# A change to a kernel

A Trainium2 kernel in raw Bass. Each change is traced through the code before it is run; then its result is given, and at the end why.

## The inputs

From the reference program:

~~~python
D_MODEL = 2048
BATCH = 1
SEQ = 256
DEPTH = 2
CHUNK = 64
N_MIXERS = 2
N_ATTN_LAYERS = (DEPTH + 1) // 2
N_CONV_LAYERS = DEPTH // 2
HEAD_DIM = 64
N_Q_HEADS = D_MODEL // HEAD_DIM
N_KV_HEADS = 8
GROUPS = N_Q_HEADS // N_KV_HEADS
WINDOW = 128
WINDOW_CHUNKS = WINDOW // CHUNK
ROPE_THETA = 500000.0
ROT_DIM = HEAD_DIM // 4
ROT_HALF = ROT_DIM // 2
CONV_WIDTH = 31
D_FF = 5632
FFN_CONV_WIDTH = 3
LN_EPS = 1e-5
ALPHA = (2.0 * DEPTH) ** 0.25
BETA = (8.0 * DEPTH) ** -0.25
kernel_name = "hybrid_swa_sink_conformer_convffn_deepnorm"
_drawn_inputs = setup_inputs
def setup_inputs(seed: int = 0) -> dict:
    key = jax.random.key(seed)
    ks = jax.random.split(key, 20)
    f32 = jnp.float32
    d, hd = D_MODEL, N_Q_HEADS * HEAD_DIM
    kvd = N_KV_HEADS * HEAD_DIM
    def nrm(k, shape, scale):
        return jax.random.normal(k, shape, f32) * scale
    return {
        "x": jax.random.normal(ks[0], (BATCH, SEQ, d), f32),
        "attn_wq": nrm(ks[1], (N_ATTN_LAYERS, d, hd), d ** -0.5),
        "attn_wk": nrm(ks[2], (N_ATTN_LAYERS, d, kvd), d ** -0.5),
        "attn_wv": nrm(ks[3], (N_ATTN_LAYERS, d, kvd), d ** -0.5 * BETA),
        "attn_wo": nrm(ks[4], (N_ATTN_LAYERS, hd, d), hd ** -0.5 * BETA),
        "attn_sinks": nrm(ks[5], (N_ATTN_LAYERS, N_Q_HEADS), 0.5),
        "conv_w_in": nrm(ks[6], (N_CONV_LAYERS, d, 2 * d), d ** -0.5),
        "conv_dw": nrm(ks[7], (N_CONV_LAYERS, CONV_WIDTH, d), CONV_WIDTH ** -0.5),
        "conv_norm_g": 1.0 + nrm(ks[8], (N_CONV_LAYERS, d), 0.02),
        "conv_norm_b": nrm(ks[9], (N_CONV_LAYERS, d), 0.02),
        "conv_w_out": nrm(ks[10], (N_CONV_LAYERS, d, d), d ** -0.5 * BETA),
        "ffn_w_up": nrm(ks[11], (DEPTH, d, 2 * D_FF), d ** -0.5),
        "ffn_dw": nrm(ks[12], (DEPTH, FFN_CONV_WIDTH, 2 * D_FF), FFN_CONV_WIDTH ** -0.5),
        "ffn_w_down": nrm(ks[13], (DEPTH, D_FF, d), D_FF ** -0.5 * BETA),
        "norm_g": 1.0 + nrm(ks[14], (DEPTH, 2, d), 0.02),
        "norm_b": nrm(ks[15], (DEPTH, 2, d), 0.02),
    }
def setup_inputs(seed=0):
    import zlib
    import numpy as np
    out = dict(_drawn_inputs(seed))
    spreads = {}
    factors = {'attn_sinks': 199.414,
     'conv_norm_g': 69.848,
     'conv_norm_b': 67.961,
     'attn_wq': 3.494,
     'attn_wk': 3.481,
     'attn_wv': 2.712,
     'attn_wo': 2.69}
    for name, (base, spread) in spreads.items():
        noise = np.random.default_rng([zlib.crc32(name.encode()), seed]).standard_normal(out[name].shape)
        drawn = base * np.exp(spread * noise) if base else spread * noise
        out[name] = __import__('jax').numpy.asarray(drawn.astype(out[name].dtype))
    for name, factor in factors.items():
        out[name] = (out[name] * factor).astype(out[name].dtype)
    return out
~~~

## The kernel

This version passes the check below. Parts that the changes do not touch are left out, as marked.

~~~python
from contextlib import ExitStack
import numpy as np
import concourse.bass as bass
from concourse import mybir
ACT = mybir.ActivationFunctionType
ALU = mybir.AluOpType
AX = mybir.AxisListType
F32 = mybir.dt.float32
F32R = mybir.dt.float32r
P = 128
T = 256
TT = T // P
D = 2048
KD = D // P
F = 5632
KF = F // P
# ... lines 17 to 21 left out
CHUNK = 64
# ... lines 23 to 26 left out
DEPTH = 2
EPS = 1e-5
ALPHA = (2.0 * DEPTH) ** 0.25
SCALE = HD ** -0.5
BANK = 512
SBUF_START = 16512
RING = 4
CE = 1024
HALF = D // 2
AB = 4
BEGUN_TAPS = 2
ACT_TAPS = [4] * (D // P - 2) + [6, 6]
PE_TAPS = [0] * (D // P - 2) + [5, 12]
# ... lines 40 to 48 stand in the diff
for _name, _elements in (("wk", D * KVD), ("wv", D * KVD), ("wq", D * D), ("wo", D * D), ("up0", D * 2 * F),
                         ("down0", F * D), ("w_in", D * 2 * D), ("w_out", D * D), ("up1", D * 2 * F),
                         ("down1", F * D)):
    TURN[_name] = _t
    _t += _elements // (P * CE * RING)
TURNS = _t
def broadcast_rows(vector, n=P):
    return bass.AP(tensor=vector.tensor, offset=vector.offset, ap=[[0, n]] + [list(d) for d in vector.ap[1:]])
def trunk(nc, x_in, wq, wk, wv, wo, sinks, w_in, conv_dw, conv_g, conv_b, w_out, w_up, ffn_dw, w_down,
          norm_g, norm_b, rope, out):
    with ExitStack() as ctx:
        def sem(name):
            return ctx.enter_context(nc.semaphore(name))
# ... lines 62 to 73 left out
        XT_AT = place[0]
        xT = put("xT", [P, KD, 2 * T], F32R)
        HT_AT = place[0]
# ... lines 77 to 94 left out
        TURNED_AT = place[0]
# ... lines 96 to 102 left out
        rows = at("rows", [P, 2, D], F32, XT_AT)
# ... lines 104 to 128 left out
        forms = at("forms", [P, KF // 2 * 8, P], F32, HT_AT)
        forms_hi = at("forms_hi", [P, 2, 7, P], F32R, XT_AT + 16384)
        forms_lo = at("forms_lo", [P, 2, 7, P], F32R, XT_AT + 23552)
        sums = at("sums", [P, 3, BANK], F32, TURNED_AT)
# ... lines 133 to 138 left out
        ps = ctx.enter_context(nc.psum_tensor("ps", [P, 8, BANK], F32))
        raw_landed = [sem(f"raw_landed{s}") for s in range(RING)]
        hi_ready, lo_ready, chunks_done = sem("hi_ready"), sem("lo_ready"), sem("chunks_done")
# ... lines 142 to 149 left out
        rows_landed = [sem(f"rows_landed{i}") for i in range(4)]
# ... lines 151 to 158 left out
        def load(sp, turn, slot, sources):
            if not (isinstance(turn, int) and turn == 0):
                sp.wait_ge(lo_ready, turn * RING + (slot + 1 - RING))
            for i, source in enumerate(sources):
                to = raw[:, slot, i * (CE // 2):(i + 1) * (CE // 2)]
                if len(source.shape) == 3:
                    to = to.rearrange("p (a c) -> p a c", a=source.shape[1])
# ... lines 166 to 175 left out
        SPLIT = {}
        def splits(eng, turn, slots=range(RING)):
            for s in slots:
                (round_hi if eng is SPLIT["act"] else take_lo)(eng, turn, s)
        def split_turns(eng, first, n):
            if n == 1:
                splits(eng, first)
            elif n > 1:
                with eng.Fori(0, n) as r:
                    splits(eng, r + first)
        def rows_chunk(pe, turn, slot, src, parts, first, last, bank_free=None, bank_done=None, middle=None):
# ... lines 187 to 242 left out
        def form_pair(pe, l, h, r):
# ... lines 244 to 252 left out
            form_product(5, buffer, w_hi[:, 2, BANK:CE], w_lo[:, 2, BANK:CE], 1, False, False
                         ).then_inc(chunks_done, 1)
            pe.wait_ge(lo_ready, chunks + 4)
            form_product(1, buffer, w_hi[:, 3, 0:BANK], w_lo[:, 3, 0:BANK], 4, first, last)
            form_product(3, buffer, w_hi[:, 3, BANK:CE], w_lo[:, 3, BANK:CE], 6, first, last
                         ).then_inc(chunks_done, 1)
            pe.wait_ge(sums_split, h * N_FORMS + (n + 1))
            form_product(2, buffer, sums_hi[:, 0], sums_lo[:, 0], 7, first, last)
            form_product(4, buffer, sums_hi[:, 1], sums_lo[:, 1], 5, first, last)
            form_product(6, buffer, sums_hi[:, 2], sums_lo[:, 2], 2, False, False).then_inc(pair_done, 1)
# ... lines 263 to 278 left out
        def groups(pe, name, n_groups, before, start, hi, lo):
            def first_chunk(hi, lo):
# ... lines 281 to 291 left out
                mm.then_inc(chunks_done, 1)
            def group(pair, b, before=None):
                for j in range(KD // 2):
# ... lines 295 to 304 left out
                    for m in range(4):
                        for kk in range(2):
                            k = 2 * j + kk
                            bank = 4 * b + m
# ... lines 309 to 319 left out
                    mm.then_inc(chunks_done, 1)
# ... lines 321 to 337 left out
        def half_loads(sp, name, kt):
            with sp.Fori(0, 2) as h:
                for k in range(kt):
                    v = w_view[name]
                    load(sp, h * (kt // RING) + (TURN[name] + k // RING), k % RING,
                         [v[:, k, bass.ds(h * HALF + n * BANK, BANK)] for n in range(2)])
        def half_loads_k(sp, name, kt):
            with sp.Fori(0, 2) as h:
                with sp.Fori(0, kt // RING) as r:
                    for s in range(RING):
                        v = w_down[int(name[-1])]
# ... lines 349 to 359 stand in the diff
                self.bank_done = sem(f"bank_done{n}")
                self.summed = sem(f"summed{n}")
                self.stats = sem(f"stats{n}")
                self.small = sem(f"small{n}")
# ... lines 364 to 369 left out
        norms = [Norm(n) for n in range(4)]
        res = sem("residual")
# ... lines 372 to 381 left out
        ffn = [Group("_up0"), Group("_up1")]
        in_free = sem("in_free")
        formed = [sem(f"formed{l}") for l in range(DEPTH)]
# ... lines 385 to 391 stand in the diff
        diag_ready, pe_taps_done = sem("diag_ready"), sem("pe_taps_done")
        halves_made, part_sum, taps_begun = sem("halves_made"), sem("part_sum"), sem("taps_begun")
        products_made, products_added = sem("products_made"), sem("products_added")
        NT = 4 * FW
        def ffn_act(a, l, g, b, t0, as_forms):
            s = ffn[l]
            turn = g * 2 + t0
            a.wait_ge(chunks_done, (turn + 2) * RING)
            for side in range(2):
                a.wait_ge(s.free, g * 2 + (side + 1 + 2))
                nc.scalar.activation(cross[:, side], ps[:, 4 * b + 2 * side:4 * b + 2 * side + 2, T:2 * T],
                                     ACT.Copy).then_inc(s.cross, 1)
# ... lines 404 to 409 left out
            if not as_forms:
                a.wait_ge(s.gated, g + 2)
                nc.scalar.activation(hT[:, bass.ds(g * 2, 2), 0:T], up[:, 0], ACT.Copy).then_inc(s.hi, 1)
# ... lines 413 to 420 left out
        def ffn_dve(v, l, g, b, t0, as_forms):
# ... lines 422 to 429 left out
            for j in range(FW):
                for n, (side, m) in enumerate(tiles):
# ... lines 432 to 439 left out
                    else:
                        v.wait_ge(s.taps, g * NT + (4 * j - 2 + n))
                        nc.vector.scalar_tensor_tensor(
                            out=conv[:, side, m, j:T], in0=up[:, side, m, 0:T - j], scalar=tap,
                            in1=conv[:, side, m, j:T], op0=ALU.mult, op1=ALU.add).then_inc(s.taps, 1)
# ... lines 445 to 449 left out
            else:
                nc.vector.tensor_tensor(up[:, 0], act[:], conv[:, 1], ALU.mult).then_inc(s.gated, 1)
# ... lines 452 to 459 left out
        def make_forms(v, l, g, turn):
# ... lines 461 to 463 left out
            nc.vector.tensor_tensor(form(0, 2), act[:, :, 0:P], conv[:, 1, :, 0:P], ALU.mult).then_inc(s.hi, 1)
            nc.vector.tensor_tensor(form(6, 2), act[:, :, P:T], conv[:, 1, :, P:T], ALU.mult).then_inc(s.gated, 1)
# ... lines 466 to 468 left out
            nc.vector.tensor_tensor(form(2), form(7), form(6), ALU.subtract).then_inc(formed[l], 1)
            nc.vector.tensor_tensor(form(3), form(1), form(7), ALU.subtract)
            v.wait_ge(formed[l], g + (-2 * FORMS_FROM))
            nc.vector.tensor_tensor(form(4), form(1), form(2), ALU.subtract).then_inc(formed[l], 1)
            v.wait_ge(formed[l], g + (1 - 2 * FORMS_FROM))
            nc.vector.tensor_tensor(form(5), form(0), form(4), ALU.subtract).then_inc(s.lo, 1)
# ... lines 475 to 500 left out
        def tile_glu(v, u):
            v.wait_ge(sigmoids, u + 1)
            v.wait_ge(chunks_done, (TURN["w_in"] + u + 1) * RING)
# ... lines 504 to 507 left out
        def tile_taps(v, u, between=None, ahead=None):
# ... lines 509 to 512 left out
            for j in range(n):
# ... lines 514 to 526 left out
                nc.vector.scalar_tensor_tensor(out=o if j == n - 1 else halves[i], in0=glu[:, u % 2, j:j + T],
                                               scalar=conv_taps[:, u, j:j + 1], in1=halves[i],
                                               op0=ALU.mult, op1=ALU.add).then_inc(taps, 1)
# ... lines 530 to 538 left out
        def bank_complete(v, s, name, kt, h, b):
            if b < 3:
                v.wait_ge(s.bank_done, 3 * h + b + 1)
            else:
                v.wait_ge(chunks_done, TURN[name] * RING + kt * (h + 1))
        def add_bank(v, n, name, kt, h, b):
            s = norms[n]
# ... lines 546 to 553 stand in the diff
                                           op0=ALU.mult, op1=ALU.add).then_inc(s.summed, 1)
        def stat(v, s, h, b):
            tok, c = b // 2, h * 2 + b % 2
            v.wait_ge(s.summed, 4 * h + b + 2)
            nc.vector.bn_stats(stats[:, tok, c, :], x[:, tok, c * BANK:(c + 1) * BANK]).then_inc(s.stats, 1)
        def deviation(v, s, tok, whole):
# ... lines 560 to 567 left out
            nc.vector.tensor_scalar(newton[:, 1, tok:tok + 1], y, y, var_eps[:, tok:tok + 1], ALU.mult, ALU.mult
# ... lines 569 to 576 left out
            else:
                nc.vector.tensor_scalar(rstd[:, 0, tok:tok + 1], newton[:, 1, tok:tok + 1], 3.0, y, ALU.subtract,
                                        ALU.mult).then_inc(s.small, 1)
# ... lines 580 to 585 left out
        def centre(v, n, tok, c, columns=slice(0, BANK)):
            cols = x[:, tok, c * BANK + columns.start:c * BANK + columns.stop]
            nc.vector.tensor_scalar(cols, cols, mv[:, tok, 0:1], rstd[:, 0, tok:tok + 1],
                                    ALU.subtract, ALU.mult).then_inc(norms[n].centred, 1)
        def shift_first(a, n):
            a.wait_ge(norms[n].small, TOK_STEPS)
            nc.scalar.activation(shift[:, 1:2], mv[:, 0, 0:1], ACT.Copy, scale=-1.0).then_inc(shift_made, 1)
            a.wait_ge(shift_made, 2 * n + 1)
            nc.scalar.activation(shift[:, 0:1], shift[:, 1:2], ACT.Copy, scale=rstd[:, 0, 0:1]).then_inc(shift_made, 1)
        def centre_first(a, n, c):
            a.wait_ge(shift_made, 2 * n + 2)
            cols = x[:, 0, c * BANK:(c + 1) * BANK]
# ... lines 598 to 621 left out
        def turn_job(pe, bank, j, toks=range(TT)):
# ... lines 623 to 628 left out
        def affine(eng, n, j, pair=range(2)):
            s = norms[n]
            eng.wait_ge(s.turned, j + 1)
            if j >= 2:
                eng.wait_ge(s.hi, j)
                eng.wait_ge(s.lo, j)
            for kk in pair:
# ... lines 636 to 638 left out
                to = turned[:, j % 2, kk]
                if j % 2:
                    nc.vector.tensor_scalar(to, src, gain, bias, ALU.mult, ALU.add).then_inc(s.affine_v, 1)
                else:
                    nc.scalar.activation(to, src, ACT.Identity, bias=bias, scale=gain).then_inc(s.affine_a, 1)
        def low(v, n, j, pair=slice(0, 2)):
# ... lines 645 to 650 left out
            nc.vector.tensor_tensor(xT[:, ks, T:2 * T], turned[:, j % 2, pair], hi, ALU.subtract).then_inc(s.lo, 1)
        def high(a, n, j, pair=slice(0, 2)):
            s = norms[n]
            a.wait_ge((s.affine_a, s.affine_v)[j % 2], 2 * (j // 2) + pair.stop)
            nc.scalar.activation(xT[:, 2 * j + pair.start:2 * j + pair.stop, 0:T], turned[:, j % 2, pair], ACT.Copy
                                 ).then_inc(s.hi, 1)
        def turn_act(a, n, between):
            a.wait_ge(norms[n].turned, 1)
            for k in range(2):
                nc.scalar.activation(xT[:, k, 0:T], ps[:, 4, k * T:(k + 1) * T], ACT.Identity,
                                     bias=norm_cols[:, 4 + n, k:k + 1], scale=norm_cols[:, n, k:k + 1]
                                     ).then_inc(norms[n].hi, 1)
            affine(a, n, 0)
            for j in range(1, KD // 2):
                if j % 2 == 0:
                    affine(a, n, j)
                high(a, n, j)
                between(j)
# ... lines 669 to 674 stand in the diff
                                               in1=rows[:, 0, c * BANK:(c + 1) * BANK], op0=ALU.mult, op1=ALU.mult
                                               ).then_inc(res, 1)
            for tok in range(TT):
                cols = x[:, tok, c * BANK:(c + 1) * BANK]
                v.wait_ge(res, n * 16 + 4 * c + tok + 1)
                nc.vector.tensor_tensor(cols, cols, rows[:, 1, c * BANK:(c + 1) * BANK], ALU.add
                                        ).then_inc(res, 1)
        def out_phase(eng, after_half, update=None):
            n = KD // RING
            for h in range(2):
                first = TURN["w_out"] + h * n
                if h == 1:
                    turn = first + 1
                    if update is not None:
                        for c in range(2, 4):
                            splits(eng, turn, [c - 2])
                            update(c)
                        splits(eng, turn, range(2, RING))
                        eng.wait_ge(res, 2 * 16)
                        turn += 1
                    split_turns(eng, turn, first + n - turn)
# ... lines 696 to 706 stand in the diff
            if i >= 1:
                a.wait_ge(pair_done, i)
            a.wait_ge(sums_made, 3 * (i + 1))
            nc.scalar.activation(sums_hi[:], sums[:], ACT.Copy).then_inc(sums_rounded, 1)
        def forms_dve(v, l, turn, r, i):
# ... lines 712 to 715 left out
            if i >= 1:
                v.wait_ge(sums_split, i)
            nc.vector.tensor_tensor(sums[:, 0], b11, b12, ALU.add).then_inc(sums_made, 1)
            nc.vector.tensor_tensor(b12, b12, b22, ALU.add).then_inc(column_sum, 1)
            v.wait_ge(sums_made, 3 * i + 1)
            nc.vector.tensor_tensor(sums[:, 1], sums[:, 0], b22, ALU.add).then_inc(sums_made, 1)
            v.wait_ge(sums_made, 3 * i + 2)
# ... lines 723 to 768 stand in the diff
        sc_done, mx_done, neg_max, sink_shift = sem("sc_done"), sem("mx_done"), sem("neg_max"), sem("sink_shift")
        exp_done, den_step, norm_done = sem("exp_done"), sem("den_step"), sem("norm_done")
        pT_turned, pT_ready, o_done, o_hi, o_lo = (sem("pT_turned"), sem("pT_ready"), sem("o_done"), sem("o_hi"),
                                                   sem("o_lo"))
# ... lines 773 to 776 left out
        CORE = TURN["wq"] * RING + KD
        def in_half(h, u):
            return HALF_UNITS * h <= u < HALF_UNITS * (h + 1)
        def slots(h):
            at_, found = 2, []
            for i in range(HALF_UNITS + (3, 2)[h]):
                n = 2 if h == 0 and i in (1, 3, 5) else 1
                found.append((HALF_UNITS * h + i, list(range(at_, at_ + n))))
                at_ += n
            return found
        HEADS = [TT * (k // 2 // 2 * 2) + TT + k // 2 % 2 + 1 if k % 2 == 0 else 0 for k in range(KD)]
        def rotate(v, view, tok, i, landed):
# ... lines 789 to 794 left out
            nc.vector.tensor_tensor(rot[:, 0, 0:h], view[:, :, 0:ROT], c, ALU.mult).then_inc(rot_step, 1)
# ... lines 796 to 820 left out
        def _(sp):
            def kv_load(name, j):
                load(sp, TURN[name] + j // RING, j % RING, [w_view[name][:, 2 * j + kk, :] for kk in range(2)])
            def x_load(i):
                for tok in range(TT):
                    cols = slice(i * BANK if i else T, (i + 1) * BANK)
                    sp.dma_start(x[:, tok, cols], x_in[0, tok * P:(tok + 1) * P, cols]).then_inc(x_landed[i], 16)
# ... lines 828 to 854 left out
        def _(pool):
# ... lines 856 to 871 left out
            pool.dma_start(sink[:], broadcast_rows(sinks)).then_inc(sink_landed, 16)
# ... lines 873 to 877 left out
            def first_low(n, name):
                turn = TURN[name]
                pool.wait_ge(lo_ready, turn * RING)
                for slot in range(2):
                    pool.wait_ge(hi_ready, turn * RING + slot + 1)
# ... lines 883 to 889 stand in the diff
            pool.wait_ge(lo_ready, (first + 1) * RING)
            def w_in_lows(turn, slots=range(RING)):
                for slot in slots:
                    pool.wait_ge(hi_ready, turn * RING + (slot + 1))
                    nc.gpsimd.tensor_tensor(w_lo[:, slot, :], raw[:, slot, :], w_hi[:, slot, :].bitcast(F32),
                                            ALU.subtract).then_inc(lo_ready, 1)
# ... lines 896 to 904 left out
            made, summed = 4 * (KD - 2), 2 * (KD - 2)
            for i in range(2):
# ... lines 907 to 910 left out
                pool.wait_ge(products_added, summed + 3 * i + 1)
                nc.gpsimd.tensor_tensor(products[:, 0:2], products[:, 0:2], products[:, 4:6], ALU.add
                                        ).then_inc(products_added, 1)
                pool.wait_ge(products_added, summed + 3 * i + 2)
                nc.gpsimd.tensor_tensor(added[:], products[:, 0], products[:, 1], ALU.add).then_inc(products_added, 1)
# ... lines 916 to 926 stand in the diff
                nc.gpsimd.tensor_tensor(x[:, 0, cols], x[:, 0, cols], rows[:, 0, cols], ALU.mult
                                        ).then_inc(first_gain, 1)
                pool.wait_ge(first_gain, c + 1)
                nc.gpsimd.tensor_tensor(x[:, 0, cols], x[:, 0, cols], rows[:, 1, cols], ALU.add
                                        ).then_inc(first_out, 1)
        @block.scalar
        def _(a):
            SPLIT["act"] = a
# ... lines 935 to 947 left out
            for t in range(2, TURN["wq"] + 1):
                if t == TURN["wq"]:
                    splits(a, t, range(RING - 1))
                    for tok in range(TT):
                        if tok == 0:
                            a.wait_ge(kv_bank_done, 2)
                        else:
                            a.wait_ge(chunks_done, TURN["wq"] * RING)
                        nc.scalar.activation(v_tok[:, tok], ps[:, 2 + tok, :], ACT.Copy).then_inc(v_copied, 1)
                    splits(a, t, [RING - 1])
                else:
                    splits(a, t)
                    if t == TURN["wv"]:
                        for tok in range(TT):
                            if tok == 0:
                                a.wait_ge(kv_bank_done, 1)
                            else:
                                a.wait_ge(chunks_done, TURN["wv"] * RING)
                            nc.scalar.activation(k_tok[:, tok], ps[:, tok, :], ACT.Copy).then_inc(copied, 1)
            splits(a, TURN["wq"] + 1)
            for i in range(TT):
                a.wait_ge(qk_turned, i + 1)
                nc.scalar.activation(kT[:, :, i * P:(i + 1) * P],
                                     ps[:, 4 + i, :].rearrange("p (g t) -> p g t", g=4), ACT.Copy).then_inc(qk_ready, 1)
            nc.scalar.preload_act_table(ACT.Exp)
            split_turns(a, TURN["wq"] + 2, 2)
            def q_out(h, b):
# ... lines 975 to 977 left out
                else:
                    a.wait_ge(chunks_done, TURN["wq"] * RING + KD * (h + 1))
                nc.scalar.activation(q_tok[:, tok, i].rearrange("p g e d -> p e g d"),
                                     ps[:, b, :].rearrange("p (e g d) -> p e g d", e=2, g=GR),
                                     ACT.Copy).then_inc(copied, 1)
# ... lines 983 to 1008 left out
            at_ = CORE
            for h in range(2):
# ... lines 1011 to 1019 left out
                at_ = start + 5
                for u, chunks in slots(h):
# ... lines 1022 to 1025 left out
                    his(at_, start + chunks[-1] + 4)
                    at_ = start + chunks[-1] + 4
            heads_out(len(UNITS) - 1)
            his(at_, CORE + 2 * KD)
            def between_hi(turn, n):
                def between(j):
                    if 1 <= j <= 2:
                        splits(a, turn, [j + 1])
                    elif 4 <= j < (5 if n == 1 else 3 + RING):
                        splits(a, turn + 1, [j - 4])
                return between
            def norm_act(n):
                def after(h, turn):
                    s = norms[n]
                    if h == 0:
                        splits(a, turn)
# ... lines 1042 to 1049 stand in the diff
                    if n < 3:
                        splits(a, turn, [0])
                    root(a, s.small, s.std, slice(0, 1), 1)
                    if n < 3:
# ... lines 1054 to 1057 left out
                    if n == 3:
                        a.wait_ge(first_known, 1)
                        for c in range(4):
                            cols = x[:, 0, c * BANK:(c + 1) * BANK]
                            nc.scalar.activation(cols, cols, ACT.Identity, bias=shift[:, 0:1],
                                                 scale=rstd[:, 0, 0:1]).then_inc(first_centred, 1)
                        root(a, s.small, s.std, slice(1, 2), TOK_STEPS + 1)
# ... lines 1065 to 1078 left out
            def ffn_phase(l):
# ... lines 1080 to 1082 left out
                for of, to in FORM_RANGES:
                    with a.Fori(of, to) as pair:
                        for b in range(2):
                            ffn_act(a, l, pair * 2 + b, b, t0, of == FORMS_FROM and b == 1)
            ffn_phase(0)
            down_phase(a, 0, norm_act(1))
            a.wait_ge(chunks_done, TURN["w_in"] * RING)
# ... lines 1090 to 1095 left out
                splits(a, TURN["w_in"] + u + 2, range(RING - 1))
            tile_sigmoid(a, KD - 1)
            tile_products(a, KD - 1)
            splits(a, TURN["w_out"], [RING - 1])
# ... lines 1100 to 1106 stand in the diff
                a.wait_ge(c_norm, i + 1)
                if i >= 2:
                    a.wait_ge(s_lo, i - 1)
                at_ = 2 * (i % 2)
# ... lines 1111 to 1113 left out
                for kk, k in enumerate(ks):
                    nc.scalar.activation(silu_out[:, at_ + kk], conv_out[:, k], ACT.Silu,
                                         bias=conv_cols[:, 1, k:k + 1], scale=conv_cols[:, 0, k:k + 1]
                                         ).then_inc(c_silu, 1)
                if i >= 2:
                    a.wait_ge(c_silu, ks[-1] + 1)
                    nc.scalar.activation(hT[:, ks[0]:ks[-1] + 1, 0:T], silu_out[:, at_:at_ + len(ks)], ACT.Copy
# ... lines 1121 to 1128 left out
        def _(v):
# ... lines 1130 to 1137 left out
            for j in range(KD // 2):
                v.wait_ge(x_hi, j + 1)
                nc.vector.tensor_tensor(xT[:, 2 * j:2 * j + 2, T:2 * T],
                                        ps[:, 4 + j % 4, :].rearrange("p (k t) -> p k t", k=2),
                                        xT[:, 2 * j:2 * j + 2, 0:T].bitcast(F32), ALU.subtract).then_inc(x_lo, 1)
# ... lines 1143 to 1153 left out
            cols = norm_cols[:].rearrange("p a t -> p (a t)")
            nc.vector.tensor_scalar(cols[:, 0:P // 2], ps[:, 4, 0:P // 2], -0.5, None, ALU.mult).then_inc(vectors_ready, 1)
            nc.vector.tensor_copy(cols[:, P // 2:P], ps[:, 4, P // 2:P]).then_inc(vectors_ready, 1)
# ... lines 1157 to 1164 left out
            nc.vector.tensor_scalar(neg_sink[:], sink[:], -1.0, None, ALU.mult).then_inc(sinks_negated, 1)
# ... lines 1166 to 1169 left out
            def peak(u):
# ... lines 1171 to 1178 left out
                nc.vector.scalar_tensor_tensor(out=sm[:, 2], in0=sm[:, 0], scalar=-SCALE, in1=neg_sink[:, heads],
                                               op0=ALU.mult, op1=ALU.min).then_inc(neg_max, 1)
                v.wait_ge(neg_max, u + 1)
                nc.vector.tensor_tensor(sm[:, 3], sink[:, heads], sm[:, 2], ALU.add).then_inc(sink_shift, 1)
            def normalise(u):
                sm = smalls[:, u % AB]
                v.wait_ge(exp_done, 5 * (u + 1))
                if UNITS[u][1] == 0:
                    nc.vector.scalar_tensor_tensor(out=sm[:, 6], in0=sm[:, 4], scalar=key_weight[:], in1=sm[:, 5],
                                                   op0=ALU.mult, op1=ALU.add).then_inc(den_step, 1)
# ... lines 1189 to 1214 left out
            at_ = CORE
            for h in range(2):
# ... lines 1217 to 1223 left out
                at_ = start + 4
                for u, chunks in slots(h):
# ... lines 1226 to 1232 left out
                    if not odd:
                        los(at_, start + chunks[-1] + 3)
# ... lines 1235 to 1238 left out
                    if odd:
                        los(at_, start + chunks[-1] + 3)
                    at_ = start + chunks[-1] + 3
            heads_low(len(UNITS) - 1)
            los(at_, CORE + 2 * KD)
            def norm_dve(n, name, kt, free=None):
                s = norms[n]
                def add(h, b):
# ... lines 1247 to 1263 stand in the diff
                        add(h, b)
                        stat(v, s, h, b)
                    v.wait_ge(s.stats, 6)
                    deviation(v, s, 0, n == 3)
                    if n == 3:
                        nc.vector.scalar_tensor_tensor(out=shift[:, 0:1], in0=mv[:, 0, 0:1], scalar=-1.0,
                                                       in1=rstd[:, 0, 0:1], op0=ALU.mult, op1=ALU.mult
                                                       ).then_inc(first_known, 1)
                    add(h, 2)
                    stat(v, s, h, 2)
                    add(h, 3)
                    stat(v, s, h, 3)
                    if n < 3:
                        v.wait_ge(s.summed, 9)
# ... lines 1278 to 1361 left out
            nc.vector.tensor_tensor(newton[:, 0], rstd[:, 1], rstd[:, 1], ALU.mult).then_inc(c_small, 1)
            v.wait_ge(c_small, 5)
            nc.vector.tensor_tensor(newton[:, 1], newton[:, 0], var_eps[:], ALU.mult).then_inc(c_small, 1)
            v.wait_ge(c_small, 6)
            nc.vector.scalar_tensor_tensor(out=rstd[:, 0], in0=newton[:, 1], scalar=3.0, in1=rstd[:, 1],
                                           op0=ALU.subtract, op1=ALU.mult).then_inc(c_small, 1)
            v.wait_ge(c_small, 7)
            nc.vector.tensor_tensor(shift[:], mv[:, :, 0], rstd[:, 0], ALU.mult).then_inc(c_shift, 1)
            def c_step(i):
# ... lines 1371 to 1375 left out
                nc.vector.tensor_tensor(o, o, scale, ALU.mult).then_inc(c_scaled, 1)
# ... lines 1377 to 1381 left out
            for i, ks in enumerate(S_STEPS):
# ... lines 1383 to 1386 left out
                at_, h = 2 * (i % 2), hT[:, ks[0]:ks[-1] + 1]
                nc.vector.tensor_tensor(h[:, :, T:2 * T], silu_out[:, at_:at_ + len(ks)], h[:, :, 0:T].bitcast(F32),
                                        ALU.subtract).then_inc(s_lo, 1)
                for chunk in w_out_chunks(i):
                    if chunk == 2:
                        v.wait_ge(lo_ready, TURN["w_out"] * RING + 2)
                    if chunk >= 2:
                        take_lo(v, TURN["w_out"] + chunk // RING, chunk % RING)
            for c in range(2):
                residual_piece(v, 1, c)
            v.wait_ge(res, 16 + 8)
            out_phase(v, norm_dve(2, "w_out", KD, ffn[1].free), lambda c: residual_piece(v, 1, c))
            ffn_phase(1)
            def finish(c):
                cols = slice(c * BANK, (c + 1) * BANK)
                v.wait_ge(res, 3 * 16 + c + 1)
                nc.vector.scalar_tensor_tensor(out=x[:, 1, cols], in0=ps[:, c, :], scalar=rstd[:, 0, 1:2],
# ... lines 1404 to 1410 stand in the diff
                nc.vector.scalar_tensor_tensor(out=ps[:, c, :], in0=x[:, 1, cols], scalar=mv[:, 1, 0:1],
                                               in1=ps[:, 4 + c, :], op0=ALU.subtract, op1=ALU.mult
                                               ).then_inc(res, 1)
# ... lines 1414 to 1417 left out
            cols, of_bank = slice(D - BANK // 2, D), slice(BANK // 2, BANK)
            nc.vector.scalar_tensor_tensor(out=ps[:, 0, of_bank], in0=x[:, 0, cols], scalar=-2.0, in1=ps[:, 7, of_bank],
                                           op0=ALU.mult, op1=ALU.mult).then_inc(res, 1)
            v.wait_ge(res, 3 * 16 + 5)
            nc.vector.tensor_tensor(x[:, 0, cols], ps[:, 0, of_bank], rows[:, 1, cols], ALU.add).then_inc(second_out, 1)
        @block.tensor
        def _(pe):
# ... lines 1425 to 1437 left out
            def first_kv_chunk():
# ... lines 1439 to 1447 left out
                mm.then_inc(chunks_done, 1)
# ... lines 1449 to 1494 left out
            def key_range(i, e, t, upper):
                at_ = t * P - CHUNK + CHUNK * upper
# ... lines 1497 to 1499 left out
            def score_pair(u):
# ... lines 1501 to 1505 left out
                for g in range(GR):
                    for e in range(2):
                        for upper in range(2):
                            o = ps[64 * upper:64 * upper + 64, 4 + e, g * P:(g + 1) * P]
                            at_ = t * P + CHUNK * upper
# ... lines 1511 to 1593 left out
            def unit_product(u, q, kk, side, of_w, of_x):
                k, col = 4 * q + kk, side * (CE // 2) + kk * P
                w = w_hi if of_w == "hi" else w_lo
                columns = slice(0, T) if of_x == "hi" else slice(T, 2 * T)
# ... lines 1598 to 1722 left out
~~~

## The check

Each version is built for the chip and then run in the instruction-level simulator with its race detector on. The run must end, and the outputs must be finite and agree with the reference within bounds. A version can fail by a data race, a semaphore race, a deadlock, NaN or inf, wrong values, a read of memory that it has not written, or a refusal by the build. The simulator fills memory that was never written with NaN and refuses most reads of bytes that still belong to an earlier tile. The race detector takes semaphore waits and drains, with what follows from them, as order. Queue order serves between TensorE's matmuls and transposes, except in the row-tile case below; on another engine it does not order a compute instruction's write after an earlier compute instruction's read, whatever the distance. It also counts as data races, when nothing orders them, two engines on one PSUM bank and 32-partition quadrant, reads included; two matmuls from different row tiles of one tiling mode into one bank and quadrant; and two Pool instructions in which different Q7 cores both read or both write the same 16 partitions, the cores being counted from each operand's start partition. A wait on an engine's compute instruction covers its earlier compute instructions. Most reads of SBUF or PSUM bytes last written under another tensor's name are refused, padding included.

## Change 1, to the kernel above

~~~diff
--- before.py
+++ after.py
@@ -40,9 +40,9 @@
 DVE_TAPS = [CW - BEGUN_TAPS - a - p for a, p in zip(ACT_TAPS, PE_TAPS)]
 BEHIND_GLU = 6
 HALF_UNITS = NKV * TT // 2
-FORMS_FROM, FORMS_TO = 4, 10
+FORMS_FROM, FORMS_TO = 3, 10
 N_FORMS = FORMS_TO - FORMS_FROM
-CORRECTIONS = 11
+CORRECTIONS = 8
 FORM_RANGES = [(0, FORMS_FROM), (FORMS_FROM, FORMS_TO), (FORMS_TO, KF // RING)]
 TURN = {}
 _t = 0
@@ -349,11 +349,15 @@
                         rowsv = v[bass.ds(r * (RING * P) + s * P, P), bass.ds(h * HALF, HALF)]
                         load(sp, h * (kt // RING) + r + TURN[name], s,
                              [rowsv[:, n * BANK:(n + 1) * BANK] for n in range(2)])
-        def load_rows(eng, n, name):
-            eng.wait_ge(chunks_done, TURN[name] * RING)
+        def load_rows(eng, n, columns):
             for i, v in enumerate((norm_g, norm_b)):
-                eng.dma_start(rows[:, i, :], broadcast_rows(v[n // 2, n % 2:n % 2 + 1])
+                eng.dma_start(rows[:, i, columns], broadcast_rows(v[n // 2, n % 2:n % 2 + 1, columns])
                               ).then_inc(rows_landed[n], 16)
+        def load_down_rows(pool, n, name):
+            pool.wait_ge(chunks_done, TURN[name] * RING)
+            load_rows(pool, n, slice(0, HALF))
+            pool.wait_ge(chunks_done, (TURN[name] + FORMS_FROM + 1) * RING)
+            load_rows(pool, n, slice(HALF, D))
         class Norm:
             def __init__(self, n):
                 self.n = n
@@ -385,7 +389,7 @@
         forms_rounded, forms_split = sem("forms_rounded"), sem("forms_split")
         sums_made, column_sum = sem("sums_made"), sem("column_sum")
         sums_rounded, sums_split, pair_done = sem("sums_rounded"), sem("sums_split"), sem("pair_done")
-        corrected = sem("corrected")
+        first_kept, corrected = sem("first_kept"), sem("corrected")
         gate_products = sem("gate_products")
         sigmoids, glu_done, pads_made = sem("sigmoids"), sem("glu_done"), sem("pads_made")
         taps, tile_done = sem("taps"), sem("tile_done")
@@ -546,8 +550,8 @@
             tok, c = b // 2, h * 2 + b % 2
             cols = x[:, tok, c * BANK:(c + 1) * BANK]
             bank_complete(v, s, name, kt, h, b)
-            if n % 2 == 1:
-                v.wait_ge(corrected, ((n - 1) + h + 1) * CORRECTIONS + 1)
+            if n % 2 == 1 and h == 1:
+                v.wait_ge(corrected, (n + 1) * CORRECTIONS + 1)
                 nc.vector.tensor_tensor(cols, cols, ps[:, b, :], ALU.add).then_inc(s.summed, 1)
                 return
             nc.vector.scalar_tensor_tensor(out=cols, in0=cols, scalar=ALPHA, in1=ps[:, b, :],
@@ -669,6 +673,8 @@
         def residual_piece(v, n, c):
             if c == 0:
                 v.wait_ge(rows_landed[n], 32)
+            if c == 2 and n != 1:
+                v.wait_ge(rows_landed[n], 64)
             for tok in range(TT):
                 cols = x[:, tok, c * BANK:(c + 1) * BANK]
                 nc.vector.scalar_tensor_tensor(out=cols, in0=cols, scalar=-0.5,
@@ -696,11 +702,13 @@
                 after_half(h, first + n)
         def forms_act(a, l, turn, r, i):
             splits(a, turn, [0, 1])
-            if i >= 2:
+            if r > FORMS_FROM + 1:
                 a.wait_ge(pair_done, i - 1)
+            elif i >= 2:
+                a.wait_ge(pair_done, i)
             g = 2 * r + 1
             a.wait_ge(ffn[l].lo, g + 2)
-            nc.scalar.activation(forms_hi[:, i % 2], forms[:, 8 * g:8 * g + 7, :], ACT.Copy).then_inc(forms_rounded, 1)
+            nc.scalar.activation(forms_hi[:, r % 2], forms[:, 8 * g:8 * g + 7, :], ACT.Copy).then_inc(forms_rounded, 1)
             splits(a, turn, [2])
             a.wait_ge(column_sum, i + 1)
             splits(a, turn, [3])
@@ -723,46 +731,81 @@
             nc.vector.tensor_tensor(sums[:, 2], sums[:, 1], b21, ALU.add).then_inc(sums_made, 1)
             v.wait_ge(forms_rounded, i + 1)
             g = 2 * r + 1
-            nc.vector.tensor_tensor(forms_lo[:, i % 2], forms[:, 8 * g:8 * g + 7, :], forms_hi[:, i % 2].bitcast(F32),
+            nc.vector.tensor_tensor(forms_lo[:, r % 2], forms[:, 8 * g:8 * g + 7, :], forms_hi[:, r % 2].bitcast(F32),
                                     ALU.subtract).then_inc(forms_split, 1)
             splits(v, turn, [2, 3])
             v.wait_ge(sums_rounded, i + 1)
             nc.vector.tensor_tensor(sums_lo[:], sums[:], sums_hi[:].bitcast(F32), ALU.subtract
                                     ).then_inc(sums_split, 1)
-        def correct(v, h, i):
+        def keep_first(a, i):
+            a.wait_ge(pair_done, (i + 1) * N_FORMS)
+            a.wait_ge(sums_split, (i + 1) * N_FORMS)
+            nc.scalar.activation(sums[:, 0], ps[:, 4, :], ACT.Copy).then_inc(first_kept, 1)
+        def correct(v, l, h):
             def block(tok, n):
                 return x[:, tok, h * HALF + n * BANK:h * HALF + (n + 1) * BANK]
             x11, x12, x21, x22 = block(0, 0), block(0, 1), block(1, 0), block(1, 1)
             p1, r6, p7, r5 = (ps[:, bank, :] for bank in range(4, 8))
+            i = 2 * l + h
+            at_ = i * CORRECTIONS + 1
+            def onto(to, part, op, first):
+                if first and h == 1:
+                    step = nc.vector.scalar_tensor_tensor(out=to, in0=to, scalar=ALPHA, in1=part, op0=ALU.mult, op1=op)
+                else:
+                    step = nc.vector.tensor_tensor(to, to, part, op)
+                step.then_inc(corrected, 1)
             v.wait_ge(pair_done, (i + 1) * N_FORMS)
-            at_ = i * CORRECTIONS + 1
-            for to, bank in ((x11, p1), (x12, r6), (x21, p1), (x22, r6)):
-                nc.vector.scalar_tensor_tensor(out=to, in0=to, scalar=ALPHA, in1=bank, op0=ALU.mult, op1=ALU.add
-                                               ).then_inc(corrected, 1)
-            for n, (to, bank, op, after) in enumerate((
-                    (x12, p1, ALU.subtract, 2), (x21, r6, ALU.subtract, 3), (x22, p1, ALU.subtract, 4),
-                    (x12, r5, ALU.add, 5), (x21, p7, ALU.add, 6), (x22, r5, ALU.add, 7), (x22, p7, ALU.subtract, 10))):
-                v.wait_ge(corrected, at_ + after)
-                nc.vector.tensor_tensor(to, to, bank, op).then_inc(corrected, 1)
+            v.wait_ge(sums_split, (i + 1) * N_FORMS)
+            if h == 0:
+                v.wait_ge(norms[2 * l + 1].summed, 5)
+            else:
+                v.wait_ge(res, 32 * l + 16)
+            v.wait_ge(first_kept, i + 1)
+            nc.vector.tensor_tensor(sums[:, 0], r6, sums[:, 0], ALU.subtract).then_inc(corrected, 1)
+            onto(x11, p1, ALU.add, True)
+            v.wait_ge(corrected, at_ + 1)
+            nc.vector.tensor_tensor(sums[:, 1], r5, sums[:, 0], ALU.add).then_inc(corrected, 1)
+            onto(x21, sums[:, 0], ALU.subtract, True)
+            v.wait_ge(corrected, at_ + 3)
+            onto(x12, sums[:, 1], ALU.add, True)
+            onto(x22, sums[:, 1], ALU.add, True)
+            v.wait_ge(corrected, at_ + 4)
+            onto(x21, p7, ALU.add, False)
+            v.wait_ge(corrected, at_ + 6)
+            onto(x22, p7, ALU.subtract, False)
         def down_phase(eng, l, after_half, update=None):
             n = KF // RING
             for h in range(2):
                 first, i = TURN[f"down{l}"] + h * n, 2 * l + h
                 if h == 0:
                     splits(eng, first + 2, [3])
-                    for c in range(RING):
-                        if update is not None:
-                            update(c)
-                        splits(eng, first + 3, [c])
-                    split_turns(eng, first + RING, FORMS_FROM - RING)
+                    if update is not None:
+                        update(0)
+                        update(1)
+                elif update is None:
+                    keep_first(eng, i - 1)
+                    split_turns(eng, first + 1, FORMS_FROM - 1)
                 else:
-                    split_turns(eng, first + 1, FORMS_FROM - 1)
+                    s = norms[2 * l + 1]
+                    splits(eng, first + 1, [0])
+                    correct(eng, l, 0)
+                    splits(eng, first + 1, [1])
+                    eng.wait_ge(corrected, 2 * l * CORRECTIONS + CORRECTIONS + 1)
+                    for b in range(4):
+                        stat(eng, s, 0, b)
+                    splits(eng, first + 1, [2, 3])
+                    update(2)
+                    splits(eng, first + 2, [0])
+                    update(3)
+                    splits(eng, first + 2, [1, 2, 3])
                 for r in range(FORMS_FROM, FORMS_TO):
-                    (forms_act if eng is SPLIT["act"] else forms_dve)(eng, l, first + r, r,
-                                                                      i * N_FORMS + r - FORMS_FROM)
+                    (forms_act if update is None else forms_dve)(eng, l, first + r, r, i * N_FORMS + r - FORMS_FROM)
                 split_turns(eng, first + FORMS_TO, n - FORMS_TO)
-                if eng is not SPLIT["act"]:
-                    correct(eng, h, i)
+                if h == 1:
+                    if update is None:
+                        keep_first(eng, i)
+                    else:
+                        correct(eng, l, 1)
                 after_half(h, first + n)
         rotated, qk_turned, qk_ready = sem("rotated"), sem("qk_turned"), sem("qk_ready")
         rot_step, copied = sem("rot_step"), sem("copied")
@@ -883,7 +926,7 @@
                     nc.gpsimd.tensor_tensor(w_lo[:, slot, :], raw[:, slot, :], w_hi[:, slot, :].bitcast(F32),
                                             ALU.subtract).then_inc(lo_ready, 1)
             first_low(0, "up0")
-            load_rows(pool, 0, "down0")
+            load_down_rows(pool, 0, "down0")
             first_low(1, "w_in")
             first = TURN["w_in"]
             pool.wait_ge(norms[1].lo, KD // 2 + 1)
@@ -916,11 +959,14 @@
                 if i == 0:
                     w_in_lows(first + KD, (0, 1))
             first_low(2, "up1")
-            load_rows(pool, 2, "down1")
+            load_down_rows(pool, 2, "down1")
             pool.wait_ge(res, 3 * 16)
             for i, v in enumerate((norm_g, norm_b)):
-                pool.dma_start(rows[:, i, :], broadcast_rows(v[1, 1:2])).then_inc(rows_landed[3], 16)
-            pool.wait_ge(rows_landed[3], 32)
+                for c in range(4):
+                    cols = slice(c * BANK, (c + 1) * BANK)
+                    pool.wait_ge(chunks_done, (TURN["down1"] + KF // RING + FORMS_FROM + 3 * i + c) * RING)
+                    pool.dma_start(rows[:, i, cols], broadcast_rows(v[1, 1:2, cols])).then_inc(rows_landed[3], 16)
+            pool.wait_ge(rows_landed[3], 128)
             for c in range(4):
                 cols = slice(c * BANK, (c + 1) * BANK if c < 3 else D - BANK // 2)
                 pool.wait_ge(first_centred, c + 1)
@@ -1042,8 +1088,8 @@
                         nc.scalar.preload_act_table(ACT.Sqrt)
                         return
                     if n == 3:
-                        a.wait_ge(rows_landed[3], 32)
-                        for c, past in enumerate((7, 6, 11, 10)):
+                        a.wait_ge(rows_landed[3], 128)
+                        for c, past in enumerate((2, 1, 8, 3)):
                             a.wait_ge(corrected, 3 * CORRECTIONS + 1 + past)
                             nc.scalar.activation(ps[:, 4 + c, :], rows[:, 0, c * BANK:(c + 1) * BANK], ACT.Copy,
                                                  scale=-0.5).then_inc(gain_kept, 1)
@@ -1100,7 +1146,8 @@
             for to, scale in ((neg_half, -0.5), (half, 0.5)):
                 nc.scalar.activation(to[:], ident[:], ACT.Copy, scale=scale).then_inc(halves_made, 1)
             nc.scalar.preload_act_table(ACT.Sqrt)
-            load_rows(a, 1, "w_out")
+            a.wait_ge(chunks_done, TURN["w_out"] * RING)
+            load_rows(a, 1, slice(0, D))
             root(a, c_small, c_std, slice(0, TT), TT)
             nc.scalar.preload_act_table(ACT.Silu)
             for i, ks in enumerate(S_STEPS):
@@ -1247,17 +1294,21 @@
                     add_bank(v, n, name, kt, h, b)
                 def after(h, turn):
                     if h == 0:
+                        if n % 2 == 1:
+                            v.wait_ge(res, 16 * n - 8)
                         add(h, 0)
                         add(h, 1)
-                        stat(v, s, h, 0)
-                        stat(v, s, h, 1)
+                        if n % 2 == 0:
+                            stat(v, s, h, 0)
+                            stat(v, s, h, 1)
                         splits(v, turn, [0])
                         add(h, 2)
                         splits(v, turn, [1])
                         add(h, 3)
                         splits(v, turn, [2])
-                        stat(v, s, h, 2)
-                        stat(v, s, h, 3)
+                        if n % 2 == 0:
+                            stat(v, s, h, 2)
+                            stat(v, s, h, 3)
                         splits(v, turn, [3])
                         return
                     for b in (0, 1):
@@ -1404,7 +1455,7 @@
                                                in1=rows[:, 1, cols], op0=ALU.mult, op1=ALU.add
                                                ).then_inc(second_out, 1)
             down_phase(v, 1, norm_dve(3, "down1", KF), lambda c: residual_piece(v, 2, c))
-            v.wait_ge(rows_landed[3], 32)
+            v.wait_ge(rows_landed[3], 128)
             v.wait_ge(gain_kept, 4)
             for c in range(4):
                 cols = slice(c * BANK, (c + 1) * BANK)
~~~

### Trace

1. Hunks in order.
   - Constants: `FORMS_FROM` 3, so `N_FORMS` 7; `CORRECTIONS` 8; `FORM_RANGES` (0,3),(3,10),(10,11).
   - `load_rows` takes columns. `load_down_rows` issues halves of `rows` in two steps on `rows_landed[n]`.
   - New semaphore `first_kept`.
   - `add_bank`: odd n with h 0 now uses the ALPHA form; h 1 waits `corrected`.
   - `residual_piece`: wait 64 at c 2, except for n 1.
   - `forms_act`/`forms_dve`: buffer `r % 2`, new `pair_done` waits.
   - `keep_first`: ACT copies bank 4 to `sums[:, 0]`. `correct` is rewritten over banks 4-7, `sums` and x. `down_phase` is reordered.
   - Pool: the last rows arrive in eight DMAs, total 128. ACT: `past` is (2, 1, 8, 3). `w_out` rows are loaded whole. `norm_dve` moves the h 0 stats for odd n.

2. Forms counts. `make_forms` waits `formed[l]` at g - 6, then g - 5. For pair 3, b 1, g is 7: waits 1 and 2, matching two increments per formed group. Pair 4 has g 9: waits 3 and 4. Pair 9 has g 19: 13 and 14. In `down_phase`, r 3 reads g 7, so the first formed pair agrees with the first form turn. Turn 10 remains plain.

3. Are all weight turns split exactly once? With h 0, both engines do `splits(first + 2, [3])`, then form turns 3 to 9, then turn 10. The earlier slots come from before, as the old text also started at that slot. With h 1, `after_half` does turn 0. ACT does `split_turns(first + 1, 2)`, turns 1 and 2. DVE does [0], [1], [2,3] of turn 1 and [0], [1,2,3] of turn 2. The sets match.

4. Does an odd `N_FORMS` break the two-deep buffers? r 3,4,5..9 uses buffers 1,0,1..1. In h 1, i 7 with r 3 takes buffer 1 straight after i 6. The line is `elif i >= 2: a.wait_ge(pair_done, i)`: 7, so pair 6 is finished. r 4, i 8 waits 8. r 5, i 9 waits 8, so pair 7 (buffer 1) is finished. In the first half i 0 and 1 use fresh buffers and i 2 waits 1. At l 1, i 14 waits 14. DVE follows through `forms_rounded`. PE's choice of `buffer` is in left-out lines; it stays unchanged, and only a choice by r agrees with this edit. It cannot be confirmed from print.

5. `corrected` values. Increments in order: 1 `sums[:, 0]`, 2 x11, 3 `sums[:, 1]`, 4 x21, 5 x12, 6 x22, 7 x21, 8 x22. That is eight, equal to `CORRECTIONS`. The old waits carried the same base of 1 (`at_ + 2` for the second result). Now `at_ + 1` covers `sums[:, 0]` before its reads, 3 covers `sums[:, 1]`, 4 covers x21, 6 covers x22. After h 0, DVE waits (2l + 1) * 8 + 1. With n 1 the adds wait 17, with n 3 they wait 33. All are exact totals.

6. Algebra. The old code gave x11 + p1; x12 + r6 - p1 + r5; x21 + p1 - r6 + p7; x22 + r6 - p1 + r5 - p7. Now `sums[:, 0]` = r6 - p1 and `sums[:, 1]` = r5 + r6 - p1. x21 subtracts the first and adds p7; x12 adds the second; x22 adds it and subtracts p7. The same four sums result. ALPHA: in h 0 it is applied by `add_bank`, then the corrections are plain; in h 1 each block's first `onto` applies it, then `add_bank` is plain. Once per block. Every DVE instruction has at most one PSUM tensor input, as the Trainium skill's PSUM page demands, because p1 was moved to SBUF first.

7. Hazards on `sums`. ACT writes `sums[:, 0]` after `sums_split` (i + 1) * 7, and DVE's split had itself waited `sums_rounded`, so both engines' last reads are ordered. DVE's overwrite waits `first_kept`. `sums[:, 1]` is written after DVE's own wait on `sums_split`. The next half's write of `sums[:, 0]` by DVE comes after the full `corrected` wait, covering reads by x21, x12 and x22. The later `turned` overlay is reached after adds that waited 17.

8. Bank conflict on bank 4? ACT reads it in `keep_first` after `pair_done`; DVE waits `first_kept` before any read. The next PE form writes must wait for `corrected`; that line is left out, but the named constant would yield 9 for the second half. Norm turning into bank 4 follows centring, which follows `corrected`. For n 3, ACT rewrites banks 4, 5, 6, 7: last DVE reads are 2 (p1), 1 (r6), 8 (p7), 3 (r5). `(2, 1, 8, 3)` agrees.

9. Hazards on x. With h 0 the adds touch columns c 0,1, after `res` 16n - 8: 8 for n 1, 40 for n 3; `update(0)`, `update(1)` give eight increments on the base of 0 or 32. `correct(l, 0)` waits `summed` 5, and `stat`'s b + 2 shows base 1 plus four adds. The stats follow the full `corrected` wait; four are made, then two in h 1 meet `wait_ge(s.stats, 6)`. With h 1, `correct` waits `res` 16 or 48, all residual steps done.

10. Can `rows_landed[n]` at 32 be met by increments of the second pair of DMAs? The skill's DMA page warns that transfers sharing a semaphore fill each other's count. Pool issues the second pair after `chunks_done` (TURN + 4) * 4, which needs turn first + 3. Its low parts are made by DVE in `forms_dve`, after `update(0)` passed the wait at 32. So the second pair is issued only after that wait. The wait at 64 is the total. For n 1 two full DMAs give 32, and c 2 has no second wait.

11. The final rows: Pool waits `res` 48, so reads of the norm 2 rows are finished. The DMAs wait turns 14 up to 11 + 3 + 3 + 3 = 20 of down1's 22, reachable. All readers wait 128 = 8 * 16, with no intermediate wait. The `rows` region is 16384 bytes, ending where `forms_hi` begins.

12. Deadlock? ACT at h 1 waits `pair_done` and `sums_split` of the previous half, both produced by work queued before. DVE's turn 1 slot 0 waits for ACT's high part, behind `keep_first`, which does not need that DVE step. DVE's `correct` waits `first_kept`, already possible. PE runs turns 0 to 2 on banks 0-3 freed by the adds, and meets banks 4-7 only at r 3, after DVE's correction in turn 1. At the end of h 1, ACT keeps and DVE corrects after turn 10, with no cycle. Pool's second row load waits turn 3, long before w_in lows are needed.

13. Weighing. No printed line yields a failure. The riskiest new access is ACT's write of `sums[:, 0]` and its read of bank 4, closed by the waits on `pair_done`, `sums_split` and `first_kept`. The remaining doubt is PE's unseen buffer index and its unseen `corrected` wait. The forecast is a pass.

Verdict before the run: it passes the check (chance of passing: 85 in 100).

### Result

The version passed the check. It also gave the right result on a Trainium2 chip.

## Why change 1 passed

A near version failed with a data race:

~~~text
PsumBankConflict: PSUM bank conflict (core 0): DVE READ(ps) and the earlier Activation READ(ps) both use PSUM bank 4, partitions 0-31, and nothing orders them: the earlier instruction is Activation instruction #608 and engine DVE is only synchronized with Activation instructions through #607.
Prior Instruction I-2818 : ACT Activation wait:S[sums_split]>=14 out=[dt.float32@sums_100_set:[[1536, 128], [1, 512]]] in=[dt.float32@ps_set+2048:[[4096, 128], [1, 512]], 0, 1, 0] func=ActivationFunctionType.Copy  update:S[first_kept]++1
[cut]
~~~

From that version to this one:

~~~diff
--- before.py
+++ after.py
@@ -761,8 +761,8 @@
             else:
                 v.wait_ge(res, 32 * l + 16)
-            onto(x11, p1, ALU.add, True)
             v.wait_ge(first_kept, i + 1)
             nc.vector.tensor_tensor(sums[:, 0], r6, sums[:, 0], ALU.subtract).then_inc(corrected, 1)
-            v.wait_ge(corrected, at_ + 2)
+            onto(x11, p1, ALU.add, True)
+            v.wait_ge(corrected, at_ + 1)
             nc.vector.tensor_tensor(sums[:, 1], r5, sums[:, 0], ALU.add).then_inc(corrected, 1)
             onto(x21, sums[:, 0], ALU.subtract, True)
@@ -1090,5 +1090,5 @@
                     if n == 3:
                         a.wait_ge(rows_landed[3], 128)
-                        for c, past in enumerate((1, 2, 8, 3)):
+                        for c, past in enumerate((2, 1, 8, 3)):
                             a.wait_ge(corrected, 3 * CORRECTIONS + 1 + past)
                             nc.scalar.activation(ps[:, 4 + c, :], rows[:, 0, c * BANK:(c + 1) * BANK], ACT.Copy,
~~~

The easiest place to break is PSUM bank 4 at the end of a down half. The new `keep_first` makes ScalarE read it (`nc.scalar.activation(sums[:, 0], ps[:, 4, :], ACT.Copy)`), and `correct` makes VectorE read it as `p1`. Both engines are released by the same `pair_done` and `sums_split` waits, which do not order one against the other. The line that orders them is `v.wait_ge(first_kept, i + 1)`, which now stands before every bank read in `correct`.

The near version issued `onto(x11, p1, ALU.add, True)` above that wait. Its message names the ACT copy with `wait:S[sums_split]>=14`, so i = 1 (14 = 2 * 7), against a DVE read of bank 4. The DVE instruction is not printed; it is likely that `onto`. At i = 0 the preceding `splits(eng, first + 1, [0])` likely covers the copy, since ScalarE rounds that slot after `keep_first`. At i = 1 `keep_first` and `correct` follow the last turn directly.

With the order changed, the sums step is the first increment and x11 the second, so the wait becomes `at_ + 1` and `past` begins `(2, 1`, the last reads of banks 4 and 5. The rule that two reads on one bank and quadrant conflict comes from the message, the check and the Trainium skill's PSUM page. The old `correct` had only VectorE reading these banks.

The trace in hindsight. The forecast was right. Step 8 decided it: "DVE waits `first_kept` before any read", together with the recount of `past` as 2, 1, 8, 3. Step 5's eight increments and its 17 and 33 recount correctly, as do step 4's `pair_done` values 7, 8, 8.

Steps 4, 8 and 12 rested partly on left-out TensorE lines: the index of `buffer`, its wait on `corrected`, and its use of banks 4 to 7 only from r 3. The pass supports these in the simulator, and the chip's right result is separate evidence. Step 12 noted that DVE's turn 1 slot 0 stands behind `keep_first`, but did not say that nothing similar orders the two reads of bank 4 at the end of h 1, which is where the near version failed.

To carry over. When a change gives a second engine a read of a PSUM bank, check that waits or drains, with what follows from them, order that read against the other engine's accesses to the bank, reads included; then recount every wait that names a step whose order moved.
